# A change to a kernel

A Trainium2 kernel in raw Bass. Each change is traced through the code before it is run; then its result is given, and at the end why.

## The inputs

From the reference program:

~~~python
D_MODEL = 1024
BATCH = 1
SEQ = 256
DEPTH = 1
RWKV_HEADS = 8
RWKV_HEAD_DIM = 64
RWKV_WIDTH = RWKV_HEADS * RWKV_HEAD_DIM
DECAY_LORA = 64
AAA_LORA = 64
MV_LORA = 32
GATE_LORA = 128
LN_X_EPS = 64e-5
MOBA_HEADS = 8
MOBA_HEAD_DIM = 64
MOBA_WIDTH = MOBA_HEADS * MOBA_HEAD_DIM
MOBA_BLOCK = 256
MOBA_TOPK = 3
Q_CHUNK = 128
REL_BUCKETS = 32
REL_MAX_DIST = 128
N_GROUPS = 4
EXPERTS_PER_GROUP = 8
N_EXPERTS = N_GROUPS * EXPERTS_PER_GROUP
FINE_TOPK = 2
D_EXPERT = 512
MOE_CHUNK = 1024
NORM_EPS = 1e-6
QK_EPS = 1e-6
IN_WIDTH = 3 * RWKV_WIDTH + 3 * MOBA_WIDTH + 2 * D_MODEL
SPLITS = [RWKV_WIDTH, 2 * RWKV_WIDTH, 3 * RWKV_WIDTH,
          3 * RWKV_WIDTH + MOBA_WIDTH, 3 * RWKV_WIDTH + 2 * MOBA_WIDTH,
          3 * RWKV_WIDTH + 3 * MOBA_WIDTH, 3 * RWKV_WIDTH + 3 * MOBA_WIDTH + D_MODEL]
kernel_name = 'hybrid_rwkv7_moba_hmoe'
~~~

The reference program's inputs, by name, type and shape:

~~~text
x: float32 [1, 256, 1024]
norm_mix_g: float32 [1, 1024]
norm_ffn_g: float32 [1, 1024]
w_in: float32 [1, 1024, 5120]
mu_rkv: float32 [1, 3, 512]
mu_x: float32 [1, 3, 1024]
w0: float32 [1, 512]
w1: float32 [1, 1024, 64]
w2: float32 [1, 64, 512]
a0: float32 [1, 512]
a1: float32 [1, 1024, 64]
a2: float32 [1, 64, 512]
g1: float32 [1, 1024, 128]
g2: float32 [1, 128, 512]
k_k: float32 [1, 512]
k_a: float32 [1, 512]
r_k: float32 [1, 8, 64]
lnx_g: float32 [1, 512]
lnx_b: float32 [1, 512]
vres_mu: float32 [0, 1024]
vres_v0: float32 [0, 512]
vres_v1: float32 [0, 1024, 32]
vres_v2: float32 [0, 32, 512]
q_gain: float32 [1, 64]
k_gain: float32 [1, 64]
rel_bias: float32 [32, 8]
w_br_rwkv: float32 [1, 512, 1024]
w_br_moba: float32 [1, 512, 1024]
w_out: float32 [1, 1024, 1024]
w_grp: float32 [1, 1024, 4]
b_grp: float32 [1, 4]
w_exp: float32 [1, 1024, 32]
b_exp: float32 [1, 32]
w_gate: float32 [1, 32, 1024, 512]
w_up: float32 [1, 32, 1024, 512]
w_down: float32 [1, 32, 512, 1024]
~~~

## The kernel

This version passes the check below. Parts that the changes do not touch are left out, as marked.

~~~python
from contextlib import ExitStack
import concourse.bass as bass
from concourse import mybir
F32 = mybir.dt.float32
F32R = mybir.dt.float32r
I32 = mybir.dt.int32
U32 = mybir.dt.uint32
ALU = mybir.AluOpType
ACT = mybir.ActivationFunctionType
AX = mybir.AxisListType
P = 128
T, D = 256, 1024
TT, KD = T // P, D // P
CW = 512
CT = CW // P
H, HD = 8, 64
NG, EG = 4, 8
NE = NG * EG
FE = 512
S = 64
NC = T // S
MAXO = 2 * T // (S + 1)
# ... lines 23 to 32 left out
C_ID, C_BO, C_MK, C_TRI, C_ONE = 0, 128, 256, 256 + 7 * 128, 256 + 8 * 128
C_DESC = C_ONE + 128
C_EB = C_DESC + NG + NE
C_IP = C_EB + NE
C_UE = C_IP + 8
C_UB = C_UE + 3 * NE
C_M0T = C_UB + 3 * NE
C_EPS = C_M0T + P
NCONST = C_EPS + 2
V_GMIX, V_MRKV, V_MX, V_W0, V_A0, V_KK, V_KA, V_RK, V_LG, V_LB, V_QG, V_KG = 0, 8, 20, 44, 48, 52, 56, 60, 64, 68, 72, 73
NVEC = 74
def bcast(ap, axis, n):
    dims = [list(d) for d in ap.ap]
    dims.insert(axis, [0, n])
    return bass.AP(ap.tensor, ap.offset, dims)
def build(nc, x, norm_mix_g, norm_ffn_g, w_in, mu_rkv, mu_x, w0, w1, w2, a0, a1, a2, g1, g2, k_k, k_a, r_k,
          lnx_g, lnx_b, q_gain, k_gain, rel_bias, w_br_rwkv, w_br_moba, w_out, w_grp, b_grp, w_exp, b_exp,
          w_gate, w_up, w_down, consts, bias_consts, slot_rows, out):
    with ExitStack() as ctx:
# ... lines 52 to 58 left out
        banks = [ctx.enter_context(nc.psum_tensor(f"bank{i}", [P, 512], F32)) for i in range(8)]
        sem_names = (
            "consts vecs lora_w lora2 biasc xin xre "
            "rms0 rms1 xsn vecT PT xT xnT xsplit musplit "
            "hi lo_d lo_p half projev "
            "prefill prefset vecmm vec vecst hank lora lt sgm loraout gout "
            "sq ssum qkv qks qkn vtT vtok score nmx prob pnorm pT pTc av avc "
# ... lines 66 to 74 stand in the diff
        slot_in = [ctx.enter_context(nc.semaphore(f"s_slot{i}")) for i in range(NS)]
        bias_rows = nc.dram_tensor("bias_rows", [H, 384], F32).ap()
        xn2_dram = nc.dram_tensor("xn2_rows", [T, D], F32).ap()
        lists = nc.dram_tensor("slot_lists", [NE * T, 4], F32).ap()
        y_dram = nc.dram_tensor("expert_rows", [2 * T, D], F32).ap()
        def R(off, *dims, p0=0, p1=P):
            n = 1
            for d in dims:
                n *= d
            v = reg[p0:p1, off:off + n]
            if len(dims) == 2:
                return v.rearrange("p (a b) -> p a b", a=dims[0])
            if len(dims) == 3:
                return v.rearrange("p (a b c) -> p a b c", a=dims[0], b=dims[1])
            if len(dims) == 4:
                return v.rearrange("p (a b c d) -> p a b c d", a=dims[0], b=dims[1], c=dims[2])
            return v
# ... lines 92 to 105 left out
        cst = R(0, NCONST)
        ident, bones, tri, ones = (cst[:, o:o + P] for o in (C_ID, C_BO, C_TRI, C_ONE))
        masks = cst[:, C_MK:C_MK + 7 * P].rearrange("p (l n) -> p l n", l=7)
        VT = R(NCONST, NVEC)
        SM = NCONST + NVEC
        st_ = R(SM, 16)
# ... lines 112 to 119 left out
        over = R(SM + 80, 20)
        rowv = R(SM + 100, 2, 2, 4)
        addr = R(SM + 116, 2, 2)
        assert SM + 120 <= 2000
        eps, lnx_eps = (cst[:, C_EPS + i:C_EPS + i + 1] for i in range(2))
        O_XNT, O_AR, O_B, O_K, O_V, O_G, O_YR, O_YM = 2000, 4056, 6104, 7128, 8152, 9176, 10200, 11224
        xnT = R(O_XNT, KD, T + 1)
        xin = R(O_AR, TT, D)
        xrs = R(O_V, TT, D)
        AR = R(O_AR, CT, 2, 2, P)
        Bc = R(O_B, CT, T)
# ... lines 131 to 157 left out
        vtm = R(O_YR, TT, CW)
        xh, xl = (xs[:, i * 2048:(i + 1) * 2048].rearrange("p (k t) -> p k t", k=KD) for i in range(2))
        ysp = xs[:, :].rearrange("p (b q c t) -> p b q c t", b=2, q=2, c=CT)
# ... lines 161 to 166 stand in the diff
        ysb = [R(O_B + 1024 * b, 2, 512, p1=S) for b in range(2)]
        ty = R(O_YR, 512, p1=S)
        ub = R(O_YR + 512, 512, p1=S)
# ... lines 170 to 175 stand in the diff
            k = 8 if kind in ("cols", "rows") else 4
            return ring[:, slot, :].rearrange("p (k n) -> p k n", k=k)
# ... lines 178 to 187 left out
        def split_hi(eng, g, b, slot, kind, j, landed):
            landed()
            if not isinstance(g, int) or g >= NB:
                eng.wait_ge(s["half"], g - NB + 1)
            eng.activation(part_view(wh, b, kind), half_view(slot, kind, j), ACT.Copy).then_inc(s["hi"], 1)
        def split_lo(eng, g, b, slot, kind, j, which):
            k = 8 if kind == "cols" else 4
            q = slice(0, 3 * k // 4) if which == "lo_d" else slice(3 * k // 4, k)
            eng.wait_ge(s["hi"], g + 1)
            eng.tensor_tensor(part_view(wl, b, kind)[:, q, :], half_view(slot, kind, j)[:, q, :],
                              part_view(wh, b, kind)[:, q, :].bitcast(F32), ALU.subtract).then_inc(s[which], 1)
# ... lines 199 to 224 left out
        def first_hi(eng, i):
            c, j, kind, o = FIRST[i]
            split_hi(eng, 2 * PRE + o, (2 * PRE + o) % NB, c, kind, j, lambda: eng.wait_ge(slot_in[c], 16))
        def first_lo(eng, i, which):
            c, j, kind, o = FIRST[i]
            split_lo(eng, 2 * PRE + o, (2 * PRE + o) % NB, c, kind, j, which)
# ... lines 231 to 260 left out
        def _(sp):
# ... lines 262 to 268 left out
            def pre_load(c):
# ... lines 270 to 281 left out
                sp.dma_start(dst, src).then_inc(pre_in[c % 2], 16)
            for c in range(PRE):
                pre_load(c)
            def moe_load(slot, view, e):
                src = view[e] if isinstance(e, int) else view[bass.ds(e, 1)].rearrange("o p n -> (o p) n")
                sp.dma_start(ring[:, slot, :], src).then_inc(slot_in[slot], 16)
# ... lines 288 to 291 left out
            sp.wait_ge(s["prefill"], 16)
            sp.wait_ge(s["y"], 2)
# ... lines 294 to 296 left out
            sp.wait_ge(s["hm"], 8)
            moe_load(5, wg_v, 2)
            def step_loads(n, parity, first=True):
                for q, (view, e) in enumerate(((wg_v, n), (wd_v, n - 1), (wu_v, n))):
# ... lines 301 to 303 left out
                    sp.wait_ge(s["lo_d"], g)
                    sp.wait_ge(s["lo_p"], g)
# ... lines 306 to 312 left out
            sp.wait_ge(s["lo_d"], g)
            sp.wait_ge(s["lo_p"], g)
            moe_load(LAST % NS, wd_v, NE - 1)
            n_over = over_count(sp)
            with sp.If(n_over > 0):
                with sp.Fori(0, n_over) as i:
                    e = sp.value_load(over[0:1, bass.ds(i + 1, 1)].bitcast(I32), min_val=0, max_val=NE - 1)
                    g = 2 * PRE + 6 * NE + 6 * i
                    sp.wait_ge(s["lo_d"], g)
                    sp.wait_ge(s["lo_p"], g)
                    for q, view in enumerate((wg_v, wu_v, wd_v)):
                        moe_load(q, view, e)
            sp.wait_ge(s["lo_d"], 2 * PRE + 6 * NE)
            sp.wait_ge(s["lo_p"], 2 * PRE + 6 * NE)
# ... lines 327 to 336 stand in the diff
            def link(ins):
                chain[0] += 1
                ins.then_inc(s["ch_p"], 1)
                pool.wait_ge(s["ch_p"], chain[0])
            last_slot, last_token, last_row = (pool.to_reg(v) for v in (NE * T - 1, T - 1, 2 * T - 1))
            for w, lo, hi in ((w1, 0, 64), (a1, 64, 128), (g1, 128, 256)):
                pool.dma_start(WL[:, :, lo:hi], w[0].rearrange("(k p) n -> p k n", p=P)).then_inc(s["lora_w"], 16)
            pool.dma_start(R(O_G, 768, p1=32), bias_consts[0:32, 0:768]).then_inc(s["biasc"], 16)
            pool.dma_start(R(O_G + 768, 8, p1=32), rel_bias[:, :]).then_inc(s["biasc"], 16)
            pool.memset(sent, 1 << 20).then_inc(s["prefset"], 1)
            pool.wait_ge(s["prefset"], 1)
            pool.dma_start(lists.rearrange("(p a) w -> p (a w)", p=P).bitcast(I32), sent).then_inc(s["prefill"], 16)
# ... lines 349 to 355 left out
            pool.tensor_tensor(WL, WL, WM, ALU.subtract).then_inc(s["musplit"], 1)
# ... lines 357 to 366 left out
            for c in range(2):
                for b in range(2):
                    for u in range(4):
                        pool.wait_ge(s["gcp"], 8 * c + 4 * b + u + 1)
# ... lines 371 to 373 left out
                for lev in range(1, 7):
                    L = 6 * c + lev - 1
                    for b in range(2):
# ... lines 377 to 380 left out
                        pool.tensor_tensor(NTo[b], GRo[b][:, :, 0, :], bcast(masks[:, lev, :], 1, 4), ALU.mult)\
                            .then_inc(s["nt"], 1)
                    if L in LEVEL_LO:
# ... lines 384 to 389 stand in the diff
                for k in range(2):
                    pool.indirect_dma_start(
# ... lines 392 to 400 stand in the diff
            lview = lists.rearrange("(c s) w -> c s w", s=S)
            def list_rows(block_):
                return lview[block_] if isinstance(block_, int) else lview[bass.ds(block_, 1)].rearrange("o s w -> (o s) w")
            def load_tidx(n, b, row):
                if not isinstance(n, int) or n >= 2:
                    pool.wait_ge(s["xg"], 16 * (n - 1))
                pool.dma_start(tidx[0:S, b, :], list_rows(row)).then_inc(s["tidx"], 16)
            def gather(n, b):
                pool.wait_ge(s["tidx"], 16 * (n + 1))
                if not isinstance(n, int) or n >= 1:
                    pool.wait_ge(s["xg"], 16 * n)
# ... lines 412 to 414 left out
                pool.indirect_dma_start(
                    out=xg[b], out_offset=None, in_=xn2_dram[:, :],
                    in_offset=bass.IndirectOffsetOnAxis(ap=tidx[0:S, b, 0:1].bitcast(U32), axis=0),
                    bounds_check=last_token, oob_is_err=False).then_inc(s["xg"], 16)
            def load_vg(n, b, row):
# ... lines 420 to 424 left out
                pool.dma_start(vgb[0:S, b, :], list_rows(row)).then_inc(s["vg"], 16)
            def scatter(n, b):
# ... lines 427 to 429 left out
                pool.indirect_dma_start(
                    out=y_dram[:, :], out_offset=bass.IndirectOffsetOnAxis(ap=vgb[0:S, b, 1:2].bitcast(U32), axis=0),
                    in_=ysb[b].rearrange("p a n -> p (a n)"), in_offset=None, bounds_check=last_row,
                    oob_is_err=False).then_inc(s["sc"], 16)
            load_tidx(0, 0, 0)
# ... lines 435 to 442 stand in the diff
                if not tail:
                    gather(n + 1, 1 - b)
                moe_lo(pool, n, n0, 1, "lo_p")
# ... lines 446 to 500 left out
        def _(act):
# ... lines 502 to 541 left out
            def two(i):
                return banks[i][:, :].rearrange("p (a t) -> p a t", a=2)
# ... lines 544 to 551 left out
            def lora_outputs():
                act.wait_ge(s["loraout"], 1)
                for ct in range(CT):
                    act.activation(Kc[:, ct, :], banks[3 + ct // 2][:, T * (ct % 2):T * (ct % 2) + T], ACT.Sigmoid,
                                   bias=VT[:, V_W0 + ct:V_W0 + ct + 1]).then_inc(s["sgm"], 1)
                act.wait_ge(s["vecst"], 16)
                for ct in range(CT):
                    act.activation(Bc[:, ct, :], banks[(5, 0)[ct // 2]][:, T * (ct % 2):T * (ct % 2) + T], ACT.Sigmoid,
                                   bias=VT[:, V_A0 + ct:V_A0 + ct + 1]).then_inc(s["sgm"], 1)
# ... lines 561 to 564 left out
            def decays(ct):
                for c in range(2):
                    act.activation(EP[:, ct, c, 1:P + 1], cs[:, ct, P * c:P * c + P], ACT.Exp, scale=-DECAY,
                                   bias=cb[:, ct, c:c + 1]).then_inc(s["expd"], 1)
                    act.activation(EN[:, ct, P * c:P * c + P], cs[:, ct, P * c:P * c + P], ACT.Exp, scale=DECAY,
                                   bias=ncb[:, ct, c:c + 1]).then_inc(s["expd"], 1)
            def root(i, b0, b1):
                act.wait_ge(s["ssum"], i + 1)
                for j, bank_i in enumerate((b0, b1)):
                    act.activation(sqb[:, i, 512 * j:512 * j + 512], banks[bank_i][:, :], ACT.Sqrt, scale=1.0 / HD,
                                   bias=eps).then_inc(s["qks"], 1)
# ... lines 576 to 606 left out
            def exps(h):
                act.wait_ge(s["nmx"], h + 1)
                for q, (lo, hi) in enumerate(((0, 256), (256, 384))):
                    act.activation(PR[:, h % 3, lo:hi], banks[6 + h % 2][:, lo:hi], ACT.Exp, bias=mx[:, h, q:q + 1],
                                   accum_out=rs[:, h, q:q + 1]).then_inc(s["prob"], 1)
# ... lines 612 to 614 left out
            def head_out(h):
                hp = slice(HD * (h % 2), HD * (h % 2) + HD)
                act.wait_ge(s["av"], h + 1)
                act.activation(ym[hp, h // 2, :], banks[6 + h % 2][hp, 0:T], ACT.Copy).then_inc(s["avc"], 1)
            for c in range(2):
# ... lines 620 to 666 left out
                act.activation(Ub, banks[1][:, :], ACT.Copy).then_inc(s["uc"], 1)
# ... lines 668 to 670 left out
            def y_hi(b, src):
                act.activation(ysp[:, b, 0], src, ACT.Copy).then_inc(s["ysplit"], 1)
# ... lines 673 to 687 left out
            act.dma_start(xrs, x[0].rearrange("(a p) d -> p a d", p=P)).then_inc(s["xre"], 16)
            pre_hi(act, 23)
            pre_hi(act, 24)
# ... lines 691 to 717 stand in the diff
            act.activation(R(O_B + 100, 2), R(O_B + 100, 2), ACT.Exp).then_inc(s["gates"], 1)
            def t_gate(n, extra=False):
                act.wait_ge(s["half"], gate_done(n, extra))
                if not isinstance(n, int) or n >= 1:
                    act.wait_ge(s["gf"], n)
                act.activation(tg, banks[0][S:2 * S, :], ACT.Copy).then_inc(s["tg"], 1)
            def t_up(n):
                act.wait_ge(s["half"], up_done(n))
                if not isinstance(n, int) or n >= 1:
                    act.wait_ge(s["uf"], n)
                act.activation(tu, banks[1][S:2 * S, :], ACT.Copy).then_inc(s["tu"], 1)
            def sigm(n):
                act.wait_ge(s["gf"], n + 1)
                if not isinstance(n, int) or n >= 1:
                    act.wait_ge(s["m"], n)
                act.activation(sg, gf, ACT.Sigmoid).then_inc(s["sg"], 1)
            def t_down(n, j, late=False):
                act.wait_ge(s["half"], down_done(n, j, late))
# ... lines 736 to 746 stand in the diff
                    t_down(n - 2, 1)
                moe_hi(act, n, n0, 1)
# ... lines 749 to 780 left out
        def _(dve):
            chain = [0]
            def link(ins):
                chain[0] += 1
                ins.then_inc(s["ch_d"], 1)
                dve.wait_ge(s["ch_d"], chain[0])
            def flink(ins, name, count):
                ins.then_inc(s[name], 1)
                dve.wait_ge(s[name], count)
# ... lines 790 to 864 left out
            dve.tensor_tensor(Bc, Bc, EN, ALU.mult).then_inc(s["bk"], 1)
# ... lines 866 to 897 left out
            for c in range(2):
                for b in range(2):
                    n = 2 * c + b
                    dve.wait_ge(s["gl"], n + 1)
# ... lines 902 to 908 stand in the diff
                        ins = dve.tensor_tensor(XXo[b][:, :, q, :], XXo[b][:, :, q, :], bcast(ident, 1, 4), ALU.add)
                    ins.then_inc(s["x0"], 1)
                for lev in range(1, 7):
                    L = 6 * c + lev - 1
# ... lines 913 to 919 stand in the diff
                            v = XXo[b][:, 2 * i:2 * i + 2]
                            ins = dve.tensor_tensor(v, v, banks[3 * b + 1 + i][:, :].rearrange("p (u q i) -> p u q i", u=2, q=2),
                                                    ALU.add)
# ... lines 923 to 939 left out
            def two(i):
                return banks[i][:, :].rearrange("p (a t) -> p a t", a=2)
# ... lines 942 to 961 left out
            dve.tensor_tensor(ysp[:, 1, 1], ym, ysp[:, 1, 0].bitcast(F32), ALU.subtract).then_inc(s["ylo"], 1)
            dve.wait_ge(s["ysplit"], 2)
            dve.tensor_tensor(ysp[:, 0, 1], yr, ysp[:, 0, 0].bitcast(F32), ALU.subtract).then_inc(s["ylo"], 1)
            def mix(g):
                j, br = (g - 20) % 2, 1 - (g - 20) // 2
                for i in range(2):
                    q = 4 * j + 2 * i
                    dve.wait_ge(s["half"], g + 1)
                    src = two(2 * (g % 2) + i)
                    sig = Z[:, 8 * br + q:8 * br + q + 2, :]
                    if g < 22:
                        dve.tensor_tensor(hTm[:, q:q + 2, :], src, sig, ALU.mult).then_inc(s["hm"], 1)
                    else:
                        link(dve.tensor_tensor(Bc[:, 2 * i:2 * i + 2, :], src, sig, ALU.mult))
                        dve.wait_ge(s["hm"], 4)
                        dve.tensor_tensor(hTm[:, q:q + 2, :], hTm[:, q:q + 2, :], Bc[:, 2 * i:2 * i + 2, :], ALU.add)\
                           .then_inc(s["hm"], 1)
            mix(20)
            pre_lo(dve, 22, "lo_d")
            mix(21)
# ... lines 982 to 991 stand in the diff
                    pre_lo(dve, g + 2, "lo_d")
# ... lines 993 to 1006 stand in the diff
            one1, one2, sel, key = (R(O_B + 128 + 64 * i, 2, NE) for i in range(4))
            lem = R(O_B + 384, 2, NE)
            cum = R(O_B + 448, 2, NE)
# ... lines 1010 to 1020 stand in the diff
                link(dve.tensor_tensor(tmp, tmp, bcast(desc, 1, 2), ALU.mult))
                link(dve.tensor_reduce(km, tmp, AX.X, ALU.max))
                link(dve.tensor_tensor(onehot, tmp, bcast(km, 2, n), ALU.is_equal))
            first_max(ggrp, gk, lg[:, :, 0:NG], sm[:, 0, :], descg, NG, sm[:, 1, :])
            flink(dve.tensor_tensor(eg, lg[:, :, 0:NG], bcast(sm[:, 0, :], 2, NG), ALU.subtract), "rt", 1)
# ... lines 1026 to 1034 left out
            flink(dve.tensor_tensor(d21, sm[:, 4, :], sm[:, 2, :], ALU.subtract), "rt", 2)
            flink(dve.tensor_tensor(sel, one1, one2, ALU.add), "cum", 1)
            dve.wait_ge(s["gates"], 2)
# ... lines 1038 to 1041 left out
            dve.wait_ge(s["rte"], 16)
            dve.tensor_copy(rowv[:, :, 0, 2], sm[:, 6, :])
            dve.tensor_tensor(rowv[:, :, 1, 2], sm[:, 6, :], d21, ALU.mult)
            dve.wait_ge(s["cumd"], 1)
            link(dve.tensor_tensor(cum, banks[5][:, 0:2 * NE].rearrange("p (a n) -> p a n", a=2),
                                   bcast(cst[:, C_EB:C_EB + NE], 1, 2), ALU.add))
            for k, oh in enumerate((one1, one2)):
                link(dve.tensor_tensor(key, oh, cum, ALU.mult))
# ... lines 1050 to 1073 stand in the diff
                    dve.wait_ge(s["half"], up_done(n - 2))
                src = banks[6][:, :].rearrange("p (k t) -> p k t", k=KD)
                flink(dve.tensor_copy(xsx[b][:, :, 0:S], src), "xsx", 2 * n + 1)
                dve.tensor_tensor(xsx[b][:, :, S:2 * S], src, xsx[b][:, :, 0:S].bitcast(F32), ALU.subtract)\
                   .then_inc(s["xsx"], 1)
            def fold_gate(n):
                dve.wait_ge(s["tg"], n + 1)
                dve.tensor_tensor(gf, banks[0][0:S, :], tg, ALU.add).then_inc(s["gf"], 1)
# ... lines 1082 to 1093 left out
            def hsplit(n, late=False):
                dve.wait_ge(s["hT"], n + 1)
                if not isinstance(n, int) or n >= 1:
                    dve.wait_ge(s["half"], down_done(n - 1, 1, late))
# ... lines 1098 to 1101 left out
            def fold_down(n, b, j):
                dve.wait_ge(s["ty"], 2 * n + j + 1)
                if j == 0 and (not isinstance(n, int) or n >= 2):
                    dve.wait_ge(s["sc"], 16 * (n - 1))
# ... lines 1106 to 1113 stand in the diff
                moe_lo(dve, n, n0, 0, "lo_d")
                gated(n - 1, 1 - b)
# ... lines 1116 to 1124 left out
                moe_lo(dve, n, n0, 4, "lo_d")
                fold_gate(n)
                moe_lo(dve, n, n0, 5, "lo_d")
# ... lines 1128 to 1133 stand in the diff
            step(NE - 2, NE - 2)
            step(NE - 1, NE - 1, tail=True)
            last_lo(dve, 0, "lo_d")
# ... lines 1137 to 1144 left out
            with dve.If(n_over > 0):
                with dve.Fori(0, n_over) as i:
# ... lines 1147 to 1152 left out
                    for q in range(3, 6):
                        over_lo(dve, i, q, "lo_d")
                    hidden(n)
                    hsplit(n, late=True)
                    dve.wait_ge(s["sc"], 16 * n)
# ... lines 1158 to 1166 stand in the diff
            pe.wait_ge(s["vecs"], 16 * 14)
            pe.transpose(banks[6][:, 0:NVEC], R(O_K, P, p1=NVEC), ident[0:NVEC, 0:NVEC]).then_inc(s["vecT"], 1)
            pe.wait_ge(s["biasc"], 32)
            pe.matmul(banks[7][0:H, 0:NV], R(O_G + 768, H, p1=32), R(O_G, NV, p1=32), start=True, stop=True)\
              .then_inc(s["vecmm"], 1)
            pe.wait_ge(s["xsn"], TT)
# ... lines 1173 to 1178 left out
            def passes(bank_ap, stat, mov, first, last, fresh):
                for i, (a, b) in enumerate(((0, 0), (0, 1), (1, 0))):
                    ins = pe.matmul(bank_ap, stat[a], mov[b], start=(first and i == 0 and fresh),
                                    stop=(last and i == 2), skip_group_check=True)
                return ins
            def ready(g):
                pe.wait_ge(s["lo_d"], g + 1)
                pe.wait_ge(s["lo_p"], g + 1)
            def project(g):
# ... lines 1188 to 1198 left out
                ins.then_inc(s["half"], 1)
# ... lines 1200 to 1257 left out
            def heads_of(h):
                return slice(HD * (h % 2), HD * (h % 2) + HD), h // 2
            def scores(h):
                hp, ct = heads_of(h)
# ... lines 1262 to 1279 left out
            def values(h):
                hp, ct = heads_of(h)
# ... lines 1282 to 1289 left out
            def early_gap(L):
# ... lines 1291 to 1293 left out
                if L == 1:
                    pe.wait_ge(s["vtok"], 2)
                    to_tokens(Bc, 0, 6).then_inc(s["tokT"], 1)
# ... lines 1297 to 1314 left out
            for c in range(2):
                tok = slice(P * c, P * c + P)
                if c == 1:
# ... lines 1318 to 1333 stand in the diff
                    L = 6 * c + lev - 1
# ... lines 1335 to 1346 stand in the diff
                        ins.then_inc(s["t1"], 1)
                    early_gap(L)
# ... lines 1349 to 1354 stand in the diff
                            pe.matmul(o[:, c0:c0 + P], XXo[b][:, u, 1, :], T1o[b][:, u, :], start=True, stop=True)
                            ins = pe.matmul(o[:, c0 + P:c0 + 2 * P], T1o[b][:, u, :], XXo[b][:, u, 1, :],
# ... lines 1357 to 1360 left out
                if c == 0:
                    pe.wait_ge(s["tok"], 4)
                for h in range(H):
                    hp, ct = heads_of(h)
# ... lines 1365 to 1378 left out
                if c == 0:
                    for h in range(H):
                        hp, ct = heads_of(h)
# ... lines 1382 to 1386 left out
                for h in range(H):
                    hp, ct = heads_of(h)
# ... lines 1389 to 1406 left out
            for g in range(20, 24):
# ... lines 1408 to 1410 left out
                if g >= 22:
                    pe.wait_ge(s["hm"], 2 * (g - 21))
                br = 1 - (g - 20) // 2
                h_, l_ = part_view(wh, g % NB, "br"), part_view(wl, g % NB, "br")
                for q in range(4):
                    for k in range(CT):
                        ins = passes(banks[2 * (g % 2) + q // 2][:, T * (q % 2):T * (q % 2) + T],
# ... lines 1418 to 1424 stand in the diff
                    pe.wait_ge(s["x2"], g - 25)
                h_, l_ = part_view(wh, g % NB, "cols"), part_view(wl, g % NB, "cols")
# ... lines 1427 to 1452 stand in the diff
            pe.matmul(banks[5][:, NE:2 * NE], tri, sel[:, 1, :], start=True, stop=False)
            pe.matmul(banks[5][:, NE:2 * NE], ones, sel[:, 0, :], start=False, stop=True)
            pe.matmul(banks[5][:, 2 * NE:3 * NE], ones, sel[:, 0, :], start=True, stop=False)
            pe.matmul(banks[5][:, 2 * NE:3 * NE], ones, sel[:, 1, :], start=False, stop=True).then_inc(s["cumd"], 1)
            def turn_x(n, b):
                pe.wait_ge(s["xg"], 16 * (n + 1))
# ... lines 1459 to 1472 left out
            def gate_half(n, b, g, buf, j):
# ... lines 1474 to 1479 left out
                ins.then_inc(s["half"], 1)
            def up_half(n, b, g, buf, j):
# ... lines 1482 to 1485 left out
                ins.then_inc(s["half"], 1)
# ... lines 1487 to 1546 left out
def shape_constants():
# ... lines 1548 to 1553 left out
    for lev in range(7):
        half = 1 << lev
# ... lines 1556 to 1604 left out
~~~

## The check

Each version is built for the chip and then run in the instruction-level simulator with its race detector on. The run must end, and the outputs must be finite and agree with the reference within bounds. A version can fail by a data race, a semaphore race, a deadlock, NaN or inf, wrong values, a read of memory that it has not written, or a refusal by the build. The simulator fills memory that was never written with NaN and refuses most reads of bytes that still belong to an earlier tile.

## Change 1, to the kernel above

~~~diff
--- before.py
+++ after.py
@@ -66,9 +66,9 @@
             "rk_sq rk_ss rk_nr cs cbias ebc expd ar bk bonus bons bonv tokT tok v_ch "
             "gram gcp gsel gl x0 nt t1 t1c dx xx z zc u uc y yc st stc st1 "
             "lnm lnc lnsq lnv lnve lnsd yr ysplit ylo "
-            "hm hsplit x2 r2 r2s r2q xn2 gbc xn2st xn2T xn2Tc wr logit rt rte cum cumd gates addr lists ovf zero "
+            "hm hhi hlo r2s x2 x2T x2Tc r2 r2q rn xn2r xn2 gbc xn2st xn2T xn2Tc wr wrg logit rt rte cum cumd gates addr lists ovf zero "
             "tidx vg xg xgT xsx tg gf sg m tu uf h hT hs ty y_ sc "
-            "ychunk fin out ch_d ch_a ch_p"
+            "ychunk0 ychunk1 fin out ch_d ch_a ch_p"
         ).split()
         s = {n: ctx.enter_context(nc.semaphore("s_" + n)) for n in sem_names}
         pre_in = [ctx.enter_context(nc.semaphore(f"s_pre{i}")) for i in range(2)]
@@ -161,6 +161,7 @@
         xsx = [xs[:, b * 1024:(b + 1) * 1024].rearrange("p (k m) -> p k m", k=KD) for b in range(2)]
         xsh = xs[:, 2048:2560].rearrange("p (k m) -> p k m", k=FE // P)
         hTm = R(O_AR, KD, T)
+        hh, hl = xl, xh
         LEVEL_LO = {0: 13, 1: 14, 10: 15, 11: 16}
         xg = [R(O_AR + 1024 * b, D, p1=S) for b in range(2)]
         tg, tu, gf, sg = (R(O_XNT + 512 * i, FE, p1=S) for i in range(4))
@@ -170,6 +171,8 @@
         hb = R(O_YM, 512, p1=S)
         Wr = R(O_YM, KD, NG + NE)
         brc = R(O_YM + KD * (NG + NE), NG + NE)
+        gcol = R(O_YM + 324, 4, 2)
+        sq2 = R(O_YM + 332, 2, 4)
         gbc = R(O_YR, D)
         yall = A(CHUNK, TT, 2 * D)
         def chunk_view(slot, kind):
@@ -327,10 +330,11 @@
             sp.wait_ge(s["sc"], 16 * NE + 16 * n_over)
             for a in range(TT):
                 sp.dma_start(yall[:, a, :], y_dram[2 * P * a:2 * P * (a + 1), :].rearrange("(p k) d -> p (k d)", k=2))\
-                  .then_inc(s["ychunk"], 16)
-            sp.wait_ge(s["fin"], 1)
-            sp.dma_start(out[0].rearrange("(a p) d -> p a d", p=P), xrs).then_inc(s["out"], 16)
-            sp.wait_ge(s["out"], 16)
+                  .then_inc(s[f"ychunk{a}"], 16)
+            for a in range(TT):
+                sp.wait_ge(s["fin"], a + 1)
+                sp.dma_start(out[0, P * a:P * a + P, :], xrs[:, a, :]).then_inc(s["out"], 16)
+            sp.wait_ge(s["out"], 16 * TT)
         @block.gpsimd
         def _(pool):
             chain = [0]
@@ -384,6 +388,18 @@
                         pre_lo(pool, LEVEL_LO[L], "lo_p")
             for g in range(17, 28):
                 pre_lo(pool, g, "lo_p")
+            for i in range(3):
+                first_lo(pool, i, "lo_p")
+            pool.wait_ge(s["gbc"], 16)
+            pool.wait_ge(s["rn"], 1)
+            xn2 = R(O_XNT, TT, D)
+            for a in range(TT):
+                pool.tensor_scalar(xn2[:, a, :], xrs[:, a, :], st_[:, 6 + a:7 + a], None, ALU.mult).then_inc(s["xn2r"], 1)
+                pool.wait_ge(s["xn2r"], a + 1)
+                pool.tensor_tensor(xn2[:, a, :], xn2[:, a, :], gbc, ALU.mult).then_inc(s["xn2"], 1)
+            pool.wait_ge(s["logit"], 1)
+            for b in range(2):
+                pool.memset(xg[b], 0.0).then_inc(s["zero"], 1)
             pool.wait_ge(s["prefill"], 16)
             pool.wait_ge(s["addr"], 1)
             for a in range(TT):
@@ -392,9 +408,6 @@
                         out=lists[:, :], out_offset=bass.IndirectOffsetOnAxis(ap=addr[:, a, k:k + 1].bitcast(U32), axis=0),
                         in_=rowv[:, a, k, :], in_offset=None, bounds_check=last_slot, oob_is_err=False)\
                         .then_inc(s["lists"], 16)
-            pool.wait_ge(s["logit"], 1)
-            for b in range(2):
-                pool.memset(xg[b], 0.0).then_inc(s["zero"], 1)
             pool.wait_ge(s["zero"], 2)
             pool.wait_ge(s["lists"], 64)
             pool.wait_ge(s["xn2st"], 16)
@@ -435,8 +448,7 @@
             gather(0, 0)
             load_tidx(1, 1, NC)
             load_vg(0, 0, 0)
-            for i in range(4):
-                first_lo(pool, i, "lo_p")
+            first_lo(pool, 3, "lo_p")
             def step(n, n0, tail=False):
                 b = n0 % 2
                 moe_lo(pool, n, n0, 0, "lo_p")
@@ -691,27 +703,34 @@
             pre_hi(act, 25)
             act.wait_ge(s["ylo"], 2)
             act.dma_start(gbc, bcast(norm_ffn_g[0], 0, P)).then_inc(s["gbc"], 16)
-            act.dma_start(Wr[:, :, 0:NG], w_grp[0].rearrange("(k p) n -> p k n", p=P)).then_inc(s["wr"], 16)
-            act.dma_start(Wr[:, :, NG:NG + NE], w_exp[0].rearrange("(k p) n -> p k n", p=P)).then_inc(s["wr"], 16)
+            for j in range(4):
+                act.dma_start(Wr[:, 2 * j:2 * j + 2, 0:NG], w_grp[0, 256 * j:256 * j + 256].rearrange("(p q) n -> p q n", q=2))\
+                   .then_inc(s["wr"], 16)
+                act.dma_start(Wr[:, 2 * j:2 * j + 2, NG:NG + NE], w_exp[0, 256 * j:256 * j + 256].rearrange("(p q) n -> p q n", q=2))\
+                   .then_inc(s["wr"], 16)
+            act.dma_start(gcol, norm_ffn_g[0].rearrange("(j p q) -> p j q", j=4, q=2)).then_inc(s["wr"], 16)
             act.dma_start(brc[:, 0:NG], bcast(b_grp[0], 0, P)).then_inc(s["wr"], 16)
             act.dma_start(brc[:, NG:NG + NE], bcast(b_exp[0], 0, P)).then_inc(s["wr"], 16)
-            act.wait_ge(s["hm"], 8)
-            act.wait_ge(s["half"], 24)
-            act.activation(xh, hTm, ACT.Copy).then_inc(s["hsplit"], 1)
+            for n, (lo, hi) in ((6, (0, 4)), (7, (4, 6)), (8, (6, 8))):
+                act.wait_ge(s["hm"], n)
+                act.activation(hh[:, lo:hi], hTm[:, lo:hi], ACT.Copy).then_inc(s["hhi"], 1)
             pre_hi(act, 26)
             pre_hi(act, 27)
-            act.wait_ge(s["x2"], 4)
-            junk2 = R(O_B, D)
-            for a in range(TT):
-                act.activation(junk2, xrs[:, a, :], ACT.Square, accum_out=st_[:, a:a + 1]).then_inc(s["r2"], 1)
-                act.wait_ge(s["r2"], a + 1)
-            act.activation(st_[:, 4:6], st_[:, 0:2], ACT.Sqrt, scale=1.0 / D, bias=eps).then_inc(s["r2q"], 1)
+            junk2 = R(O_B, 256)
+            for j in range(4):
+                act.wait_ge(s["x2"], j + 1)
+                for a in range(TT):
+                    act.activation(junk2, xrs[:, a, 256 * j:256 * j + 256], ACT.Square,
+                                   accum_out=sq2[:, a, j:j + 1]).then_inc(s["r2"], 1)
+                    act.wait_ge(s["r2"], TT * j + a + 1)
+                if j < 3:
+                    act.wait_ge(s["x2T"], j + 1)
+                    act.activation(hTm[:, 2 * j:2 * j + 2, :], two(j), ACT.Copy).then_inc(s["x2Tc"], 1)
+                    first_hi(act, j)
+            act.wait_ge(s["r2s"], 1)
+            act.activation(st_[:, 4:6], st_[:, 2:4], ACT.Sqrt, scale=1.0 / D, bias=eps).then_inc(s["r2q"], 1)
             act.wait_ge(s["xn2"], TT)
             act.dma_start(xn2_dram.rearrange("(a p) d -> p a d", p=P), R(O_XNT, TT, D)).then_inc(s["xn2st"], 16)
-            for q in range(4):
-                act.wait_ge(s["xn2T"], q + 1)
-                act.activation(hTm[:, 2 * q:2 * q + 2, :], banks[q][:, :].rearrange("p (a t) -> p a t", a=2), ACT.Copy)\
-                   .then_inc(s["xn2Tc"], 1)
             act.wait_ge(s["rt"], 1)
             act.activation(R(O_B + 80, 2, NG), R(O_B + 80, 2, NG), ACT.Exp).then_inc(s["gates"], 1)
             act.wait_ge(s["rt"], 2)
@@ -736,11 +755,9 @@
                 if not isinstance(n, int) or n >= 1 or j:
                     act.wait_ge(s["y_"], 2 * n + j)
                 act.activation(ty, banks[2 + j][S:2 * S, :], ACT.Copy).then_inc(s["ty"], 1)
-            for i in range(4):
-                first_hi(act, i)
-                if i == 3:
-                    t_gate(0)
-                    sigm(0)
+            first_hi(act, 3)
+            t_gate(0)
+            sigm(0)
             def step(n, n0):
                 moe_hi(act, n, n0, 0)
                 if not isinstance(n, int) or n >= 2:
@@ -902,7 +919,7 @@
                     dve.wait_ge(s["gsel"], 4 * n + 4)
                     for q in range(2):
                         v = XXo[b].rearrange("p (v q) x i -> p q v x i", q=2)[:, q, :, 0, :]
-                        link(dve.tensor_tensor(v, banks[4 + q][:, 0:2 * P].rearrange("p (u i) -> p u i", u=2),
+                        link(dve.tensor_tensor(v, banks[4 + q][:, 2 * P * b:2 * P * b + 2 * P].rearrange("p (u i) -> p u i", u=2),
                                                bcast(cst[:, C_M0T:C_M0T + P], 1, 2), ALU.mult))
                     link(dve.tensor_tensor(XXo[b][:, :, 1, :], GRo[b][:, :, 0, :], bcast(masks[:, 0, :], 1, 4), ALU.mult))
                     for q in range(2):
@@ -913,7 +930,6 @@
                     for b in range(2):
                         n = 2 * L + b
                         dve.wait_ge(s["dx"], n + 1)
-                        dve.wait_ge(s["x0"], 2 * c + 2)
                         if n >= 2:
                             dve.wait_ge(s["xx"], n - 1)
                         for i in range(2):
@@ -982,10 +998,15 @@
             pre_lo(dve, 23, "lo_d")
             mix(22)
             pre_lo(dve, 24, "lo_d")
+            def h_lo(n, lo, hi):
+                dve.wait_ge(s["hhi"], n)
+                dve.tensor_tensor(hl[:, lo:hi], hTm[:, lo:hi], hh[:, lo:hi].bitcast(F32), ALU.subtract).then_inc(s["hlo"], 1)
+            dve.wait_ge(s["half"], 24)
+            h_lo(1, 0, 4)
             mix(23)
+            h_lo(2, 4, 6)
+            h_lo(3, 6, 8)
             pre_lo(dve, 25, "lo_d")
-            dve.wait_ge(s["hsplit"], 1)
-            dve.tensor_tensor(xl, hTm, xh.bitcast(F32), ALU.subtract).then_inc(s["hsplit"], 1)
             dve.wait_ge(s["xre"], 16)
             for g in range(24, 28):
                 if g < 26:
@@ -993,14 +1014,18 @@
                 dve.wait_ge(s["half"], g + 1)
                 v = xrs[:, :, 256 * (g - 24):256 * (g - 23)]
                 dve.tensor_tensor(v, v, two(4 + g % 2), ALU.add).then_inc(s["x2"], 1)
+                if g == 25:
+                    dve.wait_ge(s["wr"], 16 * 11)
+                    dve.tensor_tensor(Wr, Wr, bcast(gcol.rearrange("p j q -> p (j q)"), 2, NG + NE), ALU.mult)\
+                       .then_inc(s["wrg"], 1)
+            dve.wait_ge(s["x2T"], 4)
+            dve.tensor_copy(hTm[:, 6:8, :], two(3)).then_inc(s["x2Tc"], 1)
+            dve.wait_ge(s["r2"], 8)
+            dve.tensor_reduce(st_[:, 2:4], sq2, AX.X, ALU.add).then_inc(s["r2s"], 1)
+            for i in range(3):
+                first_lo(dve, i, "lo_d")
             dve.wait_ge(s["r2q"], 1)
-            link(dve.reciprocal(st_[:, 6:8], st_[:, 4:6]))
-            dve.wait_ge(s["gbc"], 16)
-            dve.wait_ge(s["x2"], 4)
-            xn2 = R(O_XNT, TT, D)
-            for a in range(TT):
-                dve.scalar_tensor_tensor(out=xn2[:, a, :], in0=xrs[:, a, :], scalar=st_[:, 6 + a:7 + a], in1=gbc,
-                                         op0=ALU.mult, op1=ALU.mult).then_inc(s["xn2"], 1)
+            flink(dve.reciprocal(st_[:, 6:8], st_[:, 4:6]), "rn", 1)
             lg = R(O_B, 2, NG + NE)
             eg = R(O_B + 80, 2, NG)
             d21 = R(O_B + 100, 2)
@@ -1010,11 +1035,12 @@
             sm = R(O_B + 520, 8, 2)
             ggrp = R(O_B + 540, 2, NG)
             gk = R(O_B + 550, 2, NG)
-            cnt = R(O_B + 560, NE)
             descg, desce = cst[:, C_DESC:C_DESC + NG], cst[:, C_DESC + NG:C_DESC + NG + NE]
-            dve.wait_ge(s["wr"], 64)
             dve.wait_ge(s["logit"], 1)
-            link(dve.tensor_tensor(lg, banks[4][:, 0:2 * (NG + NE)].rearrange("p (a n) -> p a n", a=2), bcast(brc, 1, 2), ALU.add))
+            for a in range(TT):
+                ins = dve.scalar_tensor_tensor(out=lg[:, a, :], in0=banks[6 + a][:, 0:NG + NE], scalar=st_[:, 6 + a:7 + a],
+                                               in1=brc, op0=ALU.mult, op1=ALU.add)
+            link(ins)
             def first_max(onehot, tmp, val, m_, desc, n, km):
                 link(dve.tensor_reduce(m_, val, AX.X, ALU.max))
                 link(dve.tensor_tensor(tmp, val, bcast(m_, 2, n), ALU.is_equal))
@@ -1050,24 +1076,6 @@
                 link(dve.tensor_reduce(sm[:, k, :], key, AX.X, ALU.add))
                 ins = dve.tensor_copy(addr[:, :, k].bitcast(U32), sm[:, k, :])
             ins.then_inc(s["addr"], 1)
-            fl = R(O_B + 600, 3, NE, p1=1)
-            fl96 = R(O_B + 600, 3 * NE, p1=1)
-            inc = R(O_B + 700, 3 * NE, p1=1)
-            of = R(O_B + 100 + 4, 20, p1=1)
-            link(dve.tensor_copy(cnt[0:1, :], banks[5][0:1, 2 * NE:3 * NE]))
-            for c in range(3):
-                ins = dve.tensor_scalar(fl[:, c, :], cnt[0:1, :], S * (c + 1) + 0.5, None, ALU.is_gt)
-            link(ins)
-            link(dve.tensor_tensor_scan(inc, ones[0:1, 0:3 * NE], fl96, 0.0, ALU.mult, ALU.add))
-            link(dve.tensor_copy(over[0:1, 0:1].bitcast(I32), inc[:, 3 * NE - 1:3 * NE]))
-            link(dve.tensor_tensor(inc, inc, fl96, ALU.mult))
-            for w_, (o, col) in enumerate(((1, C_UE), (9, C_UB))):
-                for i in range(MAXO):
-                    link(dve.tensor_scalar(fl96, inc, float(i + 1), None, ALU.is_equal))
-                    link(dve.tensor_tensor(fl96, fl96, cst[0:1, col:col + 3 * NE], ALU.mult))
-                    link(dve.tensor_reduce(of[:, 0:1], fl96, AX.X, ALU.add))
-                    link(dve.tensor_copy(over[0:1, o + i:o + i + 1].bitcast(I32), of[:, 0:1]))
-            dve.sem_inc(s["ovf"], 1)
             def xsplit(n, b):
                 dve.wait_ge(s["xgT"], n + 1)
                 if not isinstance(n, int) or n >= 2:
@@ -1106,8 +1114,7 @@
                 dve.tensor_tensor(ysb[b][:, j, :], banks[2 + j][0:S, :], ty, ALU.add).then_inc(s["y_"], 1)
             dve.wait_ge(s["half"], 2 * PRE)
             xsplit(0, 0)
-            for i in range(4):
-                first_lo(dve, i, "lo_d")
+            first_lo(dve, 3, "lo_d")
             fold_gate(0)
             def step(n, n0, head=False, tail=False):
                 b = n0 % 2
@@ -1128,6 +1135,26 @@
                 fold_down(n - 1, 1 - b, 0)
             xsplit(1, 1)
             step(1, 1, head=True)
+            q0 = slice(S, S + 1)
+            cnt, inc = R(O_XNT, NE)[q0], R(O_XNT + 32, 3 * NE)[q0]
+            fl = R(O_XNT + 128, 3, NE)[q0]
+            fl96 = R(O_XNT + 128, 3 * NE)[q0]
+            eq, pick = (R(O_XNT + 256 + 768 * i, MAXO, 3 * NE)[q0] for i in range(2))
+            of = R(O_XNT + 224, 8)[q0]
+            dve.wait_ge(s["xn2st"], 16)
+            link(dve.tensor_copy(cnt, banks[5][q0, 2 * NE:3 * NE]))
+            for c in range(3):
+                ins = dve.tensor_scalar(fl[:, c, :], cnt, S * (c + 1) + 0.5, None, ALU.is_gt)
+            link(ins)
+            link(dve.tensor_tensor_scan(inc, ones[q0, 0:3 * NE], fl96, 0.0, ALU.mult, ALU.add))
+            link(dve.tensor_copy(over[0:1, 0:1].bitcast(I32), inc[:, 3 * NE - 1:3 * NE]))
+            link(dve.tensor_tensor(inc, inc, fl96, ALU.mult))
+            link(dve.tensor_tensor(eq, bcast(inc, 1, MAXO), bcast(cst[q0, C_IP:C_IP + MAXO], 2, 3 * NE), ALU.is_equal))
+            for o, col in ((1, C_UE), (9, C_UB)):
+                link(dve.tensor_tensor(pick, eq, bcast(cst[q0, col:col + 3 * NE], 1, MAXO), ALU.mult))
+                link(dve.tensor_reduce(of[:, 0:MAXO], pick, AX.X, ALU.add))
+                link(dve.tensor_copy(over[0:1, o:o + MAXO].bitcast(I32), of[:, 0:MAXO]))
+            dve.sem_inc(s["ovf"], 1)
             with dve.Fori(0, (NE - 4) // 2) as it:
                 for j in range(2):
                     step(2 * it + 2 + j, 2 + j)
@@ -1158,9 +1185,10 @@
                     for j in range(2):
                         dve.wait_ge(s["ty"], 2 * n + j + 1)
                         dve.tensor_tensor(ysb[0][:, j, :], banks[2 + j][0:S, :], ty, ALU.add).then_inc(s["y_"], 1)
-            dve.wait_ge(s["ychunk"], 32)
-            link(dve.tensor_tensor(xrs, xrs, yall[:, :, 0:D], ALU.add))
-            dve.tensor_tensor(xrs, xrs, yall[:, :, D:2 * D], ALU.add).then_inc(s["fin"], 1)
+            for a in range(TT):
+                dve.wait_ge(s[f"ychunk{a}"], 16)
+                link(dve.tensor_tensor(xrs[:, a], xrs[:, a], yall[:, a, 0:D], ALU.add))
+                dve.tensor_tensor(xrs[:, a], xrs[:, a], yall[:, a, D:2 * D], ALU.add).then_inc(s["fin"], 1)
         @block.tensor
         def _(pe):
             pe.wait_ge(s["consts"], 16)
@@ -1318,16 +1346,15 @@
                     pe.wait_ge(s["yc"], 1)
                     pe.wait_ge(s["stc"], 1)
                 for b in range(2):
-                    if b == 1:
-                        pe.wait_ge(s["x0"], 2 * c + 1)
                     for u in range(4):
                         hp, ct = heads_of(4 * b + u)
+                        o = 256 * b + P * (u // 2)
                         if b == 1:
                             pe.wait_ge(s["gcp"], 8 * c + u + 1)
                         ar = AR[hp, ct, c].rearrange("p a i -> p (a i)")
                         pe.matmul(banks[u][:, 0:256], Bc[hp, ct, tok], ar, start=True, stop=True)
                         pe.matmul(banks[u][:, 256:512], Kc[hp, ct, tok], ar, start=True, stop=True).then_inc(s["gram"], 1)
-                        ins = pe.matmul(banks[4 + u % 2][:, P * (u // 2):P * (u // 2) + P], AR[hp, ct, c, 0, :], Bc[hp, ct, tok],
+                        ins = pe.matmul(banks[4 + u % 2][:, o:o + P], AR[hp, ct, c, 0, :], Bc[hp, ct, tok],
                                         start=True, stop=True)
                     ins.then_inc(s["gl"], 1)
                 for lev in range(1, 7):
@@ -1335,12 +1362,12 @@
                     for b in range(2):
                         n = 2 * L + b
                         pe.wait_ge(s["nt"], n + 1)
-                        pe.wait_ge(s["x0"], 2 * c + 2)
+                        pe.wait_ge(s["x0"], 2 * c + 1 + b)
                         if n >= 2:
                             pe.wait_ge(s["xx"], n - 1)
                             pe.wait_ge(s["t1c"], n - 1)
                         if lev == 1:
-                            pe.wait_ge(s["gcp"], 8 * c + 8)
+                            pe.wait_ge(s["gcp"], 8 * c + 5 + 3 * b)
                         for u in range(4):
                             ins = pe.matmul(banks[3 * b][:, P * u:P * u + P], NTo[b][:, u, :], XXo[b][:, u, 0, :],
                                             start=True, stop=True)
@@ -1349,6 +1376,9 @@
                     for b in range(2):
                         n = 2 * L + b
                         pe.wait_ge(s["t1c"], n + 1)
+                        if lev == 1:
+                            pe.wait_ge(s["gcp"], 8 * c + 7 + b)
+                            pe.wait_ge(s["x0"], 2 * c + 1 + b)
                         for u in range(4):
                             o = banks[3 * b + 1 + u // 2]
                             c0 = 256 * (u % 2)
@@ -1418,7 +1448,21 @@
                                      (h_[:, k, P * q:P * q + P], l_[:, k, P * q:P * q + P]),
                                      (ysp[:, br, 0, k, :], ysp[:, br, 1, k, :]), k == 0, k == CT - 1, True)
                 ins.then_inc(s["half"], 1)
-            pe.wait_ge(s["hsplit"], 2)
+            NR_ = NG + NE
+            def turn_x2(j):
+                pe.wait_ge(s["x2"], j + 1)
+                v = xrs[:, :, 256 * j:256 * j + 256].rearrange("p a (c q) -> p a q c", q=2)
+                for q in range(2):
+                    for a in range(TT):
+                        ins = pe.transpose(banks[j][:, T * q + P * a:T * q + P * a + P], v[:, a, q, :], ident)
+                ins.then_inc(s["x2T"], 1)
+            def logits(j):
+                pe.wait_ge(s["x2Tc"], j + 1)
+                for a in range(TT):
+                    for k in (2 * j, 2 * j + 1):
+                        ins = pe.matmul(banks[6 + a][:, 0:NR_], hTm[:, k, P * a:P * a + P], Wr[:, k, :],
+                                        start=(k == 0), stop=(k == KD - 1))
+                return ins
             for g in range(24, 28):
                 ready(g)
                 if g >= 26:
@@ -1427,26 +1471,18 @@
                 for a in range(TT):
                     tk = slice(P * a, P * a + P)
                     for k in range(KD):
-                        ins = passes(banks[4 + g % 2][:, T * a:T * a + T], (xh[:, k, tk], xl[:, k, tk]),
+                        if g == 24 and a == 0 and k in (0, 4, 6):
+                            pe.wait_ge(s["hlo"], (1, 2, 3)[(0, 4, 6).index(k)])
+                        ins = passes(banks[4 + g % 2][:, T * a:T * a + T], (hh[:, k, tk], hl[:, k, tk]),
                                      (h_[:, k, :], l_[:, k, :]), k == 0, k == KD - 1, True)
                 ins.then_inc(s["half"], 1)
-            pe.wait_ge(s["xn2"], TT)
-            xn2 = R(O_XNT, TT, D)
-            for q in range(4):
-                for k in (2 * q, 2 * q + 1):
-                    for a in range(TT):
-                        o = T * (k % 2) + P * a
-                        ins = pe.transpose(banks[q][:, o:o + P], xn2[:, a, P * k:P * k + P], ident)
-                ins.then_inc(s["xn2T"], 1)
-            pe.wait_ge(s["xn2Tc"], 4)
-            pe.wait_ge(s["wr"], 64)
-            pe.wait_ge(s["x2"], 4)
-            NR_ = NG + NE
-            for a in range(TT):
-                for k in range(KD):
-                    ins = pe.matmul(banks[4][:, NR_ * a:NR_ * a + NR_], hTm[:, k, P * a:P * a + P], Wr[:, k, :],
-                                    start=(k == 0), stop=(k == KD - 1))
-            ins.then_inc(s["logit"], 1)
+                if g >= 25:
+                    turn_x2(g - 25)
+            pe.wait_ge(s["wrg"], 1)
+            for j in range(3):
+                logits(j)
+            turn_x2(3)
+            logits(3).then_inc(s["logit"], 1)
             pe.wait_ge(s["cum"], 1)
             sel = R(O_B + 256, 2, NE)
             pe.matmul(banks[5][:, 0:NE], tri, sel[:, 0, :], start=True, stop=True)
~~~

### Trace

1. Hunks in order.
 - Semaphore names: `hsplit` and `ychunk` go; `hhi hlo x2T x2Tc rn xn2r wrg ychunk0 ychunk1` come.
 - `hh, hl = xl, xh`: the two halves of `xs` swap roles.
 - `gcol`, `sq2` at O_YM+324 and O_YM+332.
 - SP: per-`a` result loads and stores.
 - Pool: `first_lo` 0..2 early, xn2 computed on Pool, `xg` memset moved ahead of the scatters.
 - ACT: eleven `wr` DMAs, split `hh` copies, per-chunk squares, `hTm` copies, early `first_hi`.
 - DVE: `gl` read at column 256*b of banks 4/5; one `x0` wait removed; `h_lo`; `Wr` scaled by `gcol`; logits from banks 6/7; overflow list moved after `step(1)` onto partition 64.
 - PE: `x0` wait before b=1 removed, `gl` columns by b, finer level waits; transposes of x2 into banks 0..3; logits into banks 6/7.

2. `hh`/`hl` over `ysp`. `ysp[:, b]` takes `xs` 2048*b to 2048*b+2047, so `hh` lies on br=1 and `hl` on br=0. br=1 is read at g=20,21, br=0 at g=22,23. ACT writes `hh[0:4]` after hm>=6, which `mix(22)` gives after half 23, so g=21 is over. Counts 7 and 8 supply q=4,5 and q=6,7. `hl` is written only after `dve.wait_ge(s["half"], 24)`. PE at g=24 waits `hlo` 1, 2, 3 at k=0, 4, 6. Closed.

3. Router layout. `turn_x2(j)` puts feature 256j+2c+q on partition c, column block T*q+P*a; `Wr[:, 2j+q]` comes from `"(p q) n -> p q n"`, feature 256j+2p+q; `gcol` uses the same `(j p q)`. The products match. DMA count: 4*2+1+2 = 11, and DVE waits 16*11 before the scale, which PE awaits through `wrg`. `gcol` occupies 324..331, after `Wr` (288) and `brc` (36); `sq2` occupies 332..339. Closed.

4. `x2Tc` has two incrementing engines: can a wait be met by the wrong one? ACT makes 1..3. DVE makes the fourth after `x2T` 4, which PE reaches after `logits(2)` has waited `x2Tc` 3. The order is fixed. PE waits 4 before `logits(3)`. Closed.

5. Deadlock around `first_hi`/`first_lo`. ACT j=0,1,2 wait x2T 1, 2, 3, given by PE after g=25, 26, 27. So half 28 is reached without any MoE work. The contiguous `hi` counter makes the four items o=0..3; whether `first_hi` waits beyond half 28 depends on NB, whose line is left out. DVE then waits r2>=8, made by eight squares on ACT that need x2 up to 4; `r2s` follows, then `first_lo` needs `hi`, already issued before ACT waits `r2s`. r2q, rn, xn2 follow in a chain with no return edge. Pool waits `logit`, which PE makes without Pool's later work. No cycle is visible.

6. xn2 on Pool: `tensor_scalar` and `tensor_tensor` use SBUF operands only, so the rule that GpSimd cannot touch PSUM holds. The second instruction waits `xn2r` a+1. `xn2` reaches 2 and ACT stores. `xg` memset lies on `hTm` and waits `logit`. Mean square: `sq2[:, a, j]` summed over j gives st_ 2:4; Sqrt with 1/D, then `rn`. DVE applies the reciprocal to the logits and adds `brc`: one PSUM input, legal.

7. Overflow block: inputs all start at partition 64, and the ones-matmul gives the same count on every partition. `eq` spans O_XNT+256..927, `pick` 1024..1695. `tg`, `tu`, `gf`, `sg` use partitions 0..63 only, and `xn2st` is awaited before the overwrite. `over` receives 1..7 and 9..15, as before. The values of C_IP and the bank for `hT` are on left-out lines. `ovf` rises later, but the printed SP use is after the loop.

8. Output: `ychunk{a}` 16 each; fin reaches 1, then 2; SP waits a+1 and stores `xrs[:, a]`. `out` waits 32. Closed.

9. Gram phase, level waits. For lev 1, b=0, T1 writes bank 0 after gcp 8c+5 (b=1, u=0 copied); b=1 writes bank 3 after 8c+8. dx for b=0 writes banks 1 and 2 after gcp 8c+7; for b=1 banks 4 and 5 after x0 2c+2, which follows DVE's reads there. The removed DVE wait on `x0` is covered by `dx` for the same b, since PE waited `x0` 2c+1+b. Closed.

10. Gram phase, banks 4 and 5. The line `pe.wait_ge(s["x0"], 2 * c + 1)` before b=1 is gone. For c=0: PE does b=0, writing banks 4/5 columns 0..255, and raises `gl` to 1. For b=1 PE waits only gcp 1, 2, 3, 4, writing bank 4 column 256 (u=0), bank 5 column 256 (u=1), bank 4 column 384 (u=2), bank 5 column 384 (u=3). DVE waits gl>=1 and gsel>=4, then reads `banks[4 + q][:, 0:256]`. Are the DVE reads ordered against those writes? PE's u=3 write needs gcp 4; DVE's start needs gsel 4. PE waits for nothing from DVE before the write, and DVE waits `gl` 1, not 2. The order is free both ways.

11. Do disjoint columns save it? The bytes differ, so values would be right if both ran cleanly. But the Trainium skill's PSUM page says a TensorE write and a VectorE read on one bank and quadrant at once collide even at disjoint columns, and that the guard must be by bank and quadrant. Both accesses cover all 128 partitions of banks 4 and 5. Before the change, the `x0` wait separated them. At c=1 the same happens with gl 3 and gcp 9..12.

12. How near in time? After gcp 4, PE runs two 256-column fp32 matmuls into bank 3 and then writes bank 5. DVE starts after gsel 4, then reads bank 4 and bank 5 in turn, with a link between. The windows can overlap; no printed line separates them.

13. Ranking. The unordered PE write and DVE read in banks 4 and 5 is the only fault that printed lines establish, and it comes early in the kernel. It is an overlap of bank and not of bytes, so a run that compares bytes alone would pass it. The other rewrites close, but for what steps 5 and 7 leave to left-out lines. The forecast is a PSUM bank conflict in the gram phase, with a fair chance of passing.

Verdict before the run: it fails with a data race (chance of passing: 47 in 100).

### Result

The version failed with a data race.

~~~text
PsumBankConflict: PSUM bank conflict (core 0): DVE READ(bank4) and the earlier PE WRITE(bank4) both use PSUM bank 4, partitions 0-31, and nothing orders them: the earlier instruction is PE instruction #675 and engine DVE is only synchronized with PE instructions through #666.
Prior Instruction I-3355 :  PE Matmult out=[dt.float32@bank4_set+384:[[512, 128], [1, 128]]] in=[dt.float32@reg_set+6872:[[12248, 64], [1, 128]], dt.float32@reg_set+5592:[[12248, 64], [1, 128]]] start_tensor_calc=True stop_tensor_calc=True tile_size=(64, 128) tile_position=(0, 0) 
Current Instruction I-1750 : DVE TensorTensor wait:S[s_gsel]>=4 out=[dt.float32@ring_set+10240:[[24576, 128], [512, 2], [1, 128]]] in=[dt.float32@bank4_set:[[512, 128], [1, 256]], dt.float32@reg_set+1676:[[12248, 128], [0, 2], [1, 128]]] op=AluOpType.mult  update:S[s_ch_d]++1
~~~

## Trying a fix

Steps 10 and 11 found it. PE Matmult I-3355 at bank4+384 is the b=1, u=2, c=0 `gl` write; DVE TensorTensor I-1750 reads bank4 columns 0..255, synchronized only through PE #666, while the write is #675. Partitions 0-31 overlap; an `x0` wait is missing.

~~~diff
--- before.py
+++ after.py
@@ -1349,5 +1349,4 @@
                     for u in range(4):
                         hp, ct = heads_of(4 * b + u)
-                        o = 256 * b + P * (u // 2)
                         if b == 1:
                             pe.wait_ge(s["gcp"], 8 * c + u + 1)
@@ -1355,4 +1354,9 @@
                         pe.matmul(banks[u][:, 0:256], Bc[hp, ct, tok], ar, start=True, stop=True)
                         pe.matmul(banks[u][:, 256:512], Kc[hp, ct, tok], ar, start=True, stop=True).then_inc(s["gram"], 1)
+                    if b == 1:
+                        pe.wait_ge(s["x0"], 2 * c + 1)
+                    for u in range(4):
+                        hp, ct = heads_of(4 * b + u)
+                        o = 256 * b + P * (u // 2)
                         ins = pe.matmul(banks[4 + u % 2][:, o:o + P], AR[hp, ct, c, 0, :], Bc[hp, ct, tok],
                                         start=True, stop=True)
~~~

The b=1 writes to banks 4 and 5 now follow `x0` 2c+1, which DVE raises after its linked b=0 reads. The b=1 gram matmuls still run without that wait. `x0` 2c+1 needs only b=0's `gl` and `gsel`, so no cycle forms, and every count stays. The remaining risk is a hidden second conflict, above all the late bank 5 read of the overflow block, whose neighbours are partly left out. Chance of passing: 80 in 100.

The patched version passed the check.

The run confirms that the `x0` wait removes the conflict in banks 4 and 5; no run tested moving the `gl` products alone, and the patched version was not run on a chip. It cures the fault, giving up the overlap of b=1's `gl` products with DVE's b=0 work. "needs only b=0's `gl` and `gsel`" is too narrow: at c=1, DVE's program order also puts its c=0 waits, such as `dx`, first. The lines that raise `gsel` and `gcp` are left out, so "no cycle forms" could not be read in full from the printed code; the passing run bears it out.

## Why change 1 failed

The rule that decides the case is on the PSUM page of the Trainium skill: guard by bank and quadrant, not by address. The kernel before change 1 had `pe.wait_ge(s["x0"], 2 * c + 1)` here. A chip would be harmed whenever the two overlap: that page measured TensorE write against VectorE read, disjoint columns included, as an error with wrong data. This kernel on a chip: not run.

The trace in hindsight. Steps 10 and 11 decided it, and they hold: the missing `x0` wait, DVE waiting `gl` 1 only, and the bank-and-quadrant rule against disjoint columns. The run also bears out step 12's last clause, that nothing orders the two. How near in time they come, the message does not say.

Step 5 (NB) and step 7 (values of C_IP, bank of `hT`) rested on left-out lines. The failing run stopped before saying anything on them. The patched version keeps those parts and passes, which supports the closing of step 5 (NB) and of the bank of `hT`, in the simulator only. The trace named no second fault, and the run of the patched version showed none.

To carry over. When a change replaces a cross-engine wait with separate columns of one PSUM bank, check that the accesses of any two engines, reads and writes alike, are still ordered wherever they share a bank and a 32-partition quadrant, since disjoint columns do not separate them.
